# A change to a kernel

A Trainium2 kernel in raw Bass. Each change is traced through the code before it is run; then its result is given, and at the end why.

## The inputs

From the reference program:

~~~python
D_MODEL = 1024
BATCH = 1
SEQ = 1024
DEPTH = 1
CHUNK = 64
QBLOCK = 128
EPS = 1e-6
GLA_HEADS = 4
GLA_DK = 64
GLA_DV = 128
GLA_GATE_RANK = 16
GLA_GATE_NORMALIZER = 16.0
GLA_LOG_GATE_MIN = -1.0
MLA_HEADS = 8
MLA_Q_RANK = 256
MLA_KV_RANK = 128
MLA_NOPE = 64
MLA_ROPE = 32
MLA_V = 64
ROPE_BASE = 10000.0
GLA_QK_W = GLA_HEADS * GLA_DK
GLA_V_W = GLA_HEADS * GLA_DV
D_PROJ = 2 * GLA_QK_W + 2 * GLA_V_W + GLA_GATE_RANK + MLA_Q_RANK + MLA_KV_RANK + MLA_ROPE
D_MIX = GLA_V_W + MLA_HEADS * MLA_V
D_FF = 4 * D_MODEL
kernel_name = 'hymba_gla_mla_sqrelu_chunk_causal'
_drawn_inputs = setup_inputs
def setup_inputs(seed: int = 0) -> dict:
    key = jax.random.key(seed)
    ks = jax.random.split(key, 20)
    f32 = jnp.float32
    def w(k, shape, fan_in):
        return jax.random.normal(k, shape, f32) * fan_in ** -0.5
    def gain(k, shape):
        return 1.0 + 0.05 * jax.random.normal(k, shape, f32)
    x = jax.random.normal(ks[0], (BATCH, SEQ, D_MODEL), f32)
    offset = jax.random.randint(ks[1], (BATCH, 1), 0, 64, dtype=jnp.int32) * CHUNK
    positions = (offset + jnp.arange(SEQ, dtype=jnp.int32)[None, :]).astype(jnp.int32)
    return {
        'x': x,
        'positions': positions,
        'attn_norm': gain(ks[2], (DEPTH, D_MODEL)),
        'w_in': w(ks[3], (DEPTH, D_MODEL, D_PROJ), D_MODEL),
        'w_gate_up': w(ks[4], (DEPTH, GLA_GATE_RANK, GLA_QK_W), GLA_GATE_RANK),
        'b_gate': 0.1 * jax.random.normal(ks[5], (DEPTH, GLA_QK_W), f32),
        'gla_out_norm': gain(ks[6], (DEPTH, GLA_DV)),
        'q_a_norm': gain(ks[7], (DEPTH, MLA_Q_RANK)),
        'w_uq': w(ks[8], (DEPTH, MLA_Q_RANK, MLA_HEADS * (MLA_NOPE + MLA_ROPE)), MLA_Q_RANK),
        'kv_a_norm': gain(ks[9], (DEPTH, MLA_KV_RANK)),
        'w_ukv': w(ks[10], (DEPTH, MLA_KV_RANK, MLA_HEADS * (MLA_NOPE + MLA_V)), MLA_KV_RANK),
        'q_head_norm': gain(ks[11], (DEPTH, MLA_NOPE + MLA_ROPE)),
        'k_head_norm': gain(ks[12], (DEPTH, MLA_NOPE + MLA_ROPE)),
        'w_out': w(ks[13], (DEPTH, D_MIX, D_MODEL), D_MIX),
        'mlp_norm': gain(ks[14], (DEPTH, D_MODEL)),
        'w_up': w(ks[15], (DEPTH, D_MODEL, D_FF), D_MODEL),
        'w_down': w(ks[16], (DEPTH, D_FF, D_MODEL), D_FF),
    }
def setup_inputs(seed=0):
    import zlib
    import numpy as np
    out = dict(_drawn_inputs(seed))
    spreads = {}
    factors = {'b_gate': 15.71,
     'q_a_norm': 8.0,
     'kv_a_norm': 7.91,
     'q_head_norm': 8.0,
     'k_head_norm': 8.0,
     'w_gate_up': 7.217,
     'gla_out_norm': 8.0,
     'mlp_norm': 4.596}
    for name, (base, spread) in spreads.items():
        noise = np.random.default_rng([zlib.crc32(name.encode()), seed]).standard_normal(out[name].shape)
        drawn = base * np.exp(spread * noise) if base else spread * noise
        out[name] = jnp.asarray(drawn.astype(out[name].dtype))
    for name, factor in factors.items():
        out[name] = (out[name] * factor).astype(out[name].dtype)
    return out
~~~

## The kernel

This version passes the check below. Parts that the changes do not touch are left out, as marked.

~~~python
from contextlib import ExitStack
import concourse.bass as bass
from concourse import mybir
F32 = mybir.dt.float32
F32R = mybir.dt.float32r
I32 = mybir.dt.int32
ALU = mybir.AluOpType
ACT = mybir.ActivationFunctionType
AX = mybir.AxisListType
P = 128
T, D, FF = 1024, 1024, 4096
NB = T // P
KT = D // P
W = 512
NH = D // W
# ... lines 16 to 23 left out
ROPE_BASE = 10000.0
SCALE = float(DQK) ** -0.5
MASKED = -1e30
C_QK, C_V, C_GATE, C_G, C_MLA = 0, 512, 1024, 1040, 1552
# ... lines 28 to 34 stand in the diff
UG = FF // W
UP_RING = 3
UW = W // 2
KP = KT // 2
# ... lines 39 to 41 left out
XORD = (0, 1, 4, 2, 5, 3, 6, 7)
# ... lines 43 to 59 left out
def layer(nc, x, positions, attn_norm, w_in, w_gate_up, b_gate, gla_out_norm, q_a_norm, w_uq,
# ... lines 61 to 68 left out
    with ctx:
        ctx.enter_context(nc.allow_non_contiguous_dma(reason="gains and positions of a few KB, laid by partition"))
        def sem(name):
            return ctx.enter_context(nc.semaphore(name))
        base = -(-nc.sbuf_base // 64) * 64
        KB = 1024
        def at(name, shape, offset, dt=F32):
            return nc.alloc_sbuf_tensor_at(name, shape, dt, offset=base + offset)
        A, B, X, E, RAW, GB, C = 0, 64 * KB, 128 * KB, 160 * KB, 192 * KB, 200 * KB, 204 * KB
        a_hi = at("a_hi", [P, 2, KT, W], A, F32R)
# ... lines 79 to 84 stand in the diff
        wi_lo = at("wi_lo", [P, SLICES, W], B + 20 * KB, F32R)
        zqkT = [at(f"zqkT{half}", [P, 2 * GT, W], (112 - 8 * half) * KB) for half in range(2)]
        g_cum = at("g_cum", [P, GT, T], 120 * KB)
        zgateT = at("zgateT", [GR, T], 124 * KB)
# ... lines 89 to 109 left out
        zm = at("zm", [P, NB, ZM], 174 * KB)
# ... lines 111 to 132 left out
        xs = at("xs", [P, NB, D], X)
        xn2 = at("xn2", [P, 2, D], E + 24 * KB)
# ... lines 135 to 159 left out
        x2_d = nc.dram_tensor("x_mid", (NB, P, D), F32, kind="Internal").ap()
# ... lines 161 to 169 left out
        ident = small("ident", [P, P])
        causal = small("causal", [P, P], I32)
        ones = small("ones", [P, P])
# ... lines 173 to 192 left out
        ps = ctx.enter_context(nc.psum_tensor("ps", [P, 8, W], F32))
        def bank4(n, parts=P):
            return ps[0:parts, n, :].rearrange("p (h c) -> p h c", c=P)
# ... lines 196 to 198 left out
            return zqkT[c // 4][:, GT:2 * GT, c % 4 * P:(c % 4 + 1) * P]
        def a_block(tile, k, b):
            return tile[:, b // 4, k, b % 4 * P:(b % 4 + 1) * P]
# ... lines 202 to 207 stand in the diff
        whi_done, wlo_done, wlo_done2 = sem("whi_done"), sem("wlo_done"), sem("wlo_done2")
        mla_hi, mla_lo, clo_done = sem("mla_hi"), sem("mla_lo"), sem("clo_done")
        ssq_ready, rstd_ready, xn_ready = sem("ssq_ready"), sem("rstd_ready"), sem("xn_ready")
        xT_ready, ahi_done, alo_done = sem("xT_ready"), sem("ahi_done"), sem("alo_done")
        z_ready, z_out = sem("z_ready"), sem("z_out")
# ... lines 213 to 243 left out
        keep_stored, pairs_ready = [sem(f"keep_stored{n}") for n in range(2)], sem("pairs_ready")
        s1_in, l_in = ([sem(f"{name}{n}") for n in range(4)] for name in ("s1_in", "l_in"))
        d_sum, dlhi_done, drhi_done, dllo_done, drlo_done = (sem(name) for name in
# ... lines 247 to 255 stand in the diff
            return raw_first[:, k - RING, :] if own_place(q, k) else raw[:, k % RING, :]
        def raw_landed(q, k):
            if own_place(q, k):
                return first_in, 32 * (KT - RING)
            return raw_in[k % RING], 32 + 16 * (2 * (q - 1) + k // RING + 1 if q else 0)
# ... lines 261 to 293 left out
        def up_factor(product):
# ... lines 295 to 297 left out
            half, ks = {P1: (0, slice(0, KP)), P2: (0, slice(KP, KT)), P5: (1, slice(0, KP)), P3: (1, slice(KP, KT))}[product]
            return a_hi[:, half, ks, :], a_lo[:, half, ks, :]
        def t_place(n, b):
            cols = slice((b - NB // 2) * P, (b - NB // 2 + 1) * P)
            if n == 0:
                return a_hi[:, 1, 0:KP, cols], a_lo[:, 1, 0:KP, cols]
# ... lines 304 to 353 left out
        def scores_at(i):
            first, n = score_banks(i)[0], len(score_banks(i))
            return ps[:, first:first + n, :].rearrange("p a n -> p (a n)")
# ... lines 357 to 370 left out
            return None
        @block.sync
        def _(sp):
# ... lines 374 to 379 stand in the diff
                    piece(0, k, w_in_d[k, :, C_MLA:C_MLA + MLA_W])
                    sp.dma_start(raw_tile(0, k)[:, MLA_W:ZM],
                                 w_in_d[k, :, C_GATE:C_GATE + GR]).then_inc(raw_landed(0, k)[0], 16)
# ... lines 383 to 385 left out
            sp.dma_start(x0[:, 0, 0:W], x_d[0, :, 0:W]).then_inc(x_in[0], 16)
# ... lines 387 to 405 left out
            def stores(s):
# ... lines 407 to 412 left out
                if b is not None:
# ... lines 414 to 416 left out
                if b is not None:
                    blk = slice(b * P, (b + 1) * P)
# ... lines 419 to 422 left out
                if s == HEADS_T_AT[-1]:
# ... lines 424 to 427 left out
                    for n in range(2):
                        half = slice(n * NB // 2, (n + 1) * NB // 2)
                        sp.dma_start(m_v[:, half, :], v_d[half].rearrange("b p n -> p b n")).then_inc(v_in[n], 16)
                    queries(1)
            for q in range(IN_GROUPS):
                if q + 1 < IN_GROUPS:
                    for k in range(RING + 2):
                        in_piece(q + 1, k)
                if q == 0:
                    sp.wait_ge(alo_done, 2 * NB)
# ... lines 438 to 440 left out
                if q + 1 < IN_GROUPS:
                    for k in range(RING + 2, KT):
# ... lines 443 to 445 left out
                else:
                    for k in range(RING):
# ... lines 448 to 453 left out
            sp.wait_ge(z_ready, NB * IN_GROUPS)
# ... lines 455 to 460 left out
            for k in range(RING, KT):
                piece(IN_GROUPS, k, w_out_d[0, row_tile(IN_GROUPS, k)])
            sp.wait_ge(pv_done, len(STEPS) // 2)
            sp.dma_start(gain[:, :], mlp_norm[0].partition_broadcast(P)).then_inc(gain_in, 16)
            for i in range(2):
                for b in range(4 * i, 4 * i + 4):
                    sp.dma_start(xs[:, XPOS[b], :], x_d[b]).then_inc(x_in[b], 16)
                for k in range(RING * i, RING * i + RING):
# ... lines 469 to 472 left out
            sp.wait_ge(z_ready, NB * (IN_GROUPS + 1))
# ... lines 474 to 477 left out
            sp.wait_ge(z_ready, NB * Q_UP)
# ... lines 479 to 561 left out
            def result_out(half, n, last_pass):
                for k in range(4):
                    b, cols = 4 * half + k, slice(n * W, (n + 1) * W)
# ... lines 565 to 576 left out
        def _(pool):
            steps = [0]
            def step(ins):
                steps[0] += 1
                ins.then_inc(pool_step, 1)
                pool.wait_ge(pool_step, steps[0])
            def rsqrt(dst, src, n, ready):
                step(pool.tensor_scalar(dst, src, 1.0 / n, EPS, ALU.mult, ALU.add))
                pool.tensor_tensor(dst, dst, minus_half[:, 0:dst.shape[-1]], ALU.pow).then_inc(ready, 1)
            def low_part(q, k):
                pool.wait_ge(whi_done, KT * q + k + 1)
                pool.tensor_tensor(w_lo[q % 2][:, row_tile(q, k), :], raw_tile(q, k), w_hi[q % 2][:, row_tile(q, k), :].bitcast(F32),
                                   ALU.subtract).then_inc(wlo_done, 1)
            def in_low_part(q, k):
                width = ZM if q == 0 else W
                n = KT * q + k
                pool.wait_ge(whi_done, n + 1)
                pool.tensor_tensor(wi_lo[:, n % SLICES, 0:width], raw_tile(q, k)[:, 0:width],
                                   wi_hi[:, n % SLICES, 0:width].bitcast(F32), ALU.subtract).then_inc(wlo_done, 1)
# ... lines 596 to 601 stand in the diff
            step(pool.memset(minus_half[:, :], -0.5))
            x_rstd(0)
            x_rstd(1)
            pool.dma_start(places[:, :], positions[0].rearrange("(b p) -> p b", p=P)).then_inc(consts_in, 16)
# ... lines 606 to 611 left out
            step(pool.memset(causal[:, :], 1))
            step(pool.affine_select(out=causal[:, :], in_=causal[:, :], compare_op=ALU.is_ge, fill=0.0,
                                    base=0, pattern=[[1, P]], channel_multiplier=-1))
# ... lines 615 to 621 stand in the diff
            pool.dma_start(gqk[:, 1, :], k_head_norm[0].partition_broadcast(P)).then_inc(phase_in, 16)
            pool.dma_start(hg[0:NOPE, 0:1], q_head_norm[0, 0:NOPE].unsqueeze(1)).then_inc(phase_in, 16)
            pool.dma_start(hg[0:NOPE, 1:2], k_head_norm[0, 0:NOPE].unsqueeze(1)).then_inc(phase_in, 16)
            pool.dma_start(gn[:, :], gla_out_norm[0].partition_broadcast(P)).then_inc(phase_in, 16)
            pool.dma_start(wgate[:, :], w_gate_up[0]).then_inc(phase_in, 16)
            def behind(s):
                if s == NB - 1:
                    pool.wait_ge(phase_in, 96)
                    pool.tensor_scalar(hg[:, 0:1], hg[:, 0:1], SCALE, None, ALU.mult).then_inc(gqk_ready, 1)
                b = prep(s, LATENT_SUMS)
                if b is not None:
                    pool.wait_ge(c_ss_ready, 2 * b + 2)
                    rsqrt(c_rs[:, b, :], c_ss[:, b, :], 1.0, c_rs_ready)
                b = prep(s, LATENTS_T)
                if b is not None:
                    if b >= 2:
                        pool.wait_ge(headT_ready, 2 * (b - 1))
                    else:
                        pool.wait_ge(alo_done, 2 * NB)
                    pool.wait_ge(z_out, b + 1)
                    pool.tensor_copy(m_qk[:, b % 2, MH:2 * MH, NOPE:DQK],
                                     zm[:, b, QR + KVR:MLA_W].unsqueeze(1).broadcast_to([P, MH, ROPE])).then_inc(kpe_ready, 1)
                b = prep(s, HEAD_SUMS)
                if b is not None:
                    pool.wait_ge(h_ss_ready, b + 1)
                    rsqrt(h_rs[:, :], h_ss[:, :], 1.0, h_rs_ready)
            pool.wait_ge(wlo_done, KT)
            for q in range(IN_GROUPS):
                for b in range(NB):
# ... lines 651 to 654 left out
                    behind(NB * q + b)
# ... lines 656 to 699 left out
            for pos in range(NB):
# ... lines 701 to 703 left out
                rsqrt(rstd[:, 1, pos:pos + 1], ssq[:, 1, pos:pos + 1], D, rstd_ready)
# ... lines 705 to 721 left out
        def _(act):
            steps = [0]
            def step(ins):
                steps[0] += 1
                ins.then_inc(act_step, 1)
                act.wait_ge(act_step, steps[0])
            def copy(dst, src, scale=1.0):
                return act.activation(dst, src, ACT.Copy, scale=scale)
            def in_high_part(q, k):
                width = ZM if q == 0 else W
                n = KT * q + k
                act.wait_ge(*raw_landed(q, k))
                if n >= SLICES:
                    q0, k0 = divmod(n - SLICES, KT)
                    if k0 == KT - 1:
                        act.wait_ge(z_ready, NB * (q0 + 1))
                    else:
                        act.wait_ge(slice_free, (KT - 1) * q0 + k0 + 1)
                copy(wi_hi[:, n % SLICES, 0:width], raw_tile(q, k)[:, 0:width]).then_inc(whi_done, 1)
            def high_part(q, k):
                act.wait_ge(*raw_landed(q, k))
                copy(w_hi[q % 2][:, row_tile(q, k), :], raw_tile(q, k)).then_inc(whi_done, 1)
            def square_x(r, b):
                if NB * r + b:
                    act.wait_ge(ssq_ready, NB * r + b)
                if r and b >= 2:
                    act.wait_ge(xT_ready, 2 * (NB + b - 1))
# ... lines 749 to 759 stand in the diff
                act.wait_ge(x_in[b], x_landed(b, 1))
                square_x(0, b)
            def behind(s):
                b = heads_T(s)
                if b is not None:
# ... lines 765 to 769 left out
                    copy(q_stage[:, 0:4, :], bank4(4, DQK), hg[0:DQK, 0:1])
                    copy(q_stage[:, 4:8, :], bank4(5, DQK), hg[0:DQK, 0:1]).then_inc(qT_out, 1)
                b = prep(s, LATENT_SUMS)
                if b is not None:
# ... lines 774 to 780 left out
                if b is not None:
                    if b == 0:
                        act.wait_ge(alo_done, 2 * NB)
                        act.wait_ge(consts_in, 64)
                    act.wait_ge(cT_ready, b + 1)
                    for i in range(3):
                        last = copy(c_hi[:, i, :], ps[:, 3, i * P:(i + 1) * P], ga[:, i:i + 1])
                    last.then_inc(cT_out, 1)
                if s == GATE_T:
                    act.wait_ge(gateT_ready, 1)
                    for i in range(2):
                        copy(zgateT[:, i * W:(i + 1) * W], ps[0:GR, 5 + i, :]).then_inc(gateT_out, 1)
                b = prep(s, HEADS)
                if b is not None:
# ... lines 795 to 798 left out
                    for i in range(2):
                        copy(qk[:, 4 * i:4 * i + 4, :], ps[:, 4 + i, 0:4 * DQK].rearrange("p (h d) -> p h d", d=DQK))
                    for i in range(2):
                        h = 4 * i
                        kv = bank4(6 + i)
                        copy(qk[:, MH + h:MH + h + 4, 0:NOPE], kv[:, :, 0:NOPE])
                        last = copy(v_stage[:, h * MV:(h + 4) * MV].rearrange("p (h d) -> p h d", d=MV), kv[:, :, NOPE:NOPE + MV])
# ... lines 806 to 815 left out
                if s == LOGITS + 1:
                    act.wait_ge(logit_out, 2 * GT)
                    step(act.activation(g_cum[:, :, :], g_cum[:, :, :], ACT.Exp, scale=-1.0))
# ... lines 819 to 842 stand in the diff
                if b == NB - 1:
                    for k in range(2, KT):
# ... lines 845 to 850 stand in the diff
                for b in range(NB):
                    if q == 2:
                        act.wait_ge(z_ready, NB * q + b + 1)
                        if b >= 1:
                            act.wait_ge(z_out, NB * q + b)
                        act.activation(tanh_g[:, :], ps[:, (NB * q + b) % 3, :], ACT.Tanh, scale=0.5).then_inc(tanh_ready, 1)
                    if q + 1 < IN_GROUPS and b in (0, NB - 1):
                        for k in range(0, 2) if b == 0 else range(2, KT):
                            in_high_part(q + 1, k)
                    behind(NB * q + b)
# ... lines 861 to 872 left out
            def gla_mix_hi(c):
                act.wait_ge(ogT_ready, c + 1)
                copy(a_block(a_hi, slice(0, GH), c), bank4(7)).then_inc(g_mix_hi, 1)
            def gla(c, n):
                if n == 2 and c >= 1:
                    gla_mix_hi(c - 1)
                if n == 4 and c + 1 < NB:
                    act.wait_ge(keT_ready, c + 1)
                    act.wait_ge(sc_ready, 2 * c + 2)
                    copy(ke_tok[:, :], ps[:, 7, 2 * P:4 * P]).then_inc(keT_out, 1)
                if n == 6 and c + 1 < NB:
                    gla_exps(c + 1)
                if n == 7:
# ... lines 886 to 888 left out
                    act.activation(osq[:, :, :], bank4(7), ACT.Square).then_inc(osq_ready, 1)
# ... lines 890 to 897 left out
            def pT_copy(i):
                if by_scalar(i):
# ... lines 900 to 902 left out
                    copy(m_pT[:, i % 3, 0:n, :], bank4(bank)[:, 0:n, :]).then_inc(pT_out, 1)
            def mla_mix_hi(p, half):
                act.wait_ge(pv_done, 8 * p + 4 * half + 4)
                copy(a_hi[:, half, GH + p, :], ps[:, 6, :]).then_inc(m_mix_hi, 1)
# ... lines 907 to 935 left out
            act.wait_ge(z_ready, NB * (IN_GROUPS + 1))
            def x_high(pos):
                b = XORD[pos]
                for j in range(2):
                    half = slice(KP * j, KP * j + KP)
                    act.wait_ge(xT_ready, 2 * (NB + pos) + j + 1)
                    if not late(pos):
                        copy((x11_own, x21_own)[j][:, :, b * P:(b + 1) * P], bank4(xt_bank(pos, j))).then_inc(x_own_out, 1)
                    elif j == 0:
# ... lines 945 to 947 left out
                        copy(t_new[1][:, :, :], bank4(xt_bank(pos, j))).then_inc(x12_out, 1)
                        continue
                    copy(a_block(a_hi, half, b), bank4(xt_bank(pos, j))).then_inc(ahi_done, 1)
            def t_high(pos, which):
                for n in which:
                    act.wait_ge(t_ready, 4 * late_before(pos) + n + 1)
                    copy(t_place(n, XORD[pos])[0], t_new[n][:, :, :]).then_inc(thi_done, 1)
            def up_high(g, product):
                n = turn_of(g, product)
                if n < UP_RING:
                    act.wait_ge(x2_stored[n], 32)
                    act.wait_ge(xn_ready, NB + 2 * n + 2)
# ... lines 960 to 966 left out
                copy(ua_hi[n % UP_RING][:, :, :], up_source(g, product)).then_inc(uhi_done, 1)
            def first_parts(g, product):
                for i in range(2):
                    act.wait_ge(part_ready, 2 * turn_of(g, product) + i + 1)
                    if product == P1:
                        if g >= 2:
                            act.wait_ge(stage_ready, 6 * (g - 2) + 3 + 2 * i)
                        copy(u_two[:, g % 2, i, :], ps[:, up_bank(g, P1, i), :]).then_inc(p1_out, 1)
                    else:
                        if g >= 1:
                            act.wait_ge(stage_ready, 6 * (g - 1) + 4 + 2 * i)
                        copy(p_five[:, i, :], ps[:, up_bank(g, P5, i), :]).then_inc(p5_out, 1)
            def first_squares(g):
                for i in range(2):
# ... lines 981 to 987 left out
                    step(act.activation(to, ps[:, up_bank(g, P2, i), :], ACT.Relu))
# ... lines 989 to 1017 left out
            for t in range(D_STEPS):
# ... lines 1019 to 1030 left out
                copy(slot(dl_hi, t), left_source(t)).then_inc(dlhi_done, 1)
# ... lines 1032 to 1037 left out
                copy(slot(dr_hi, t), right_source(t)).then_inc(drhi_done, 1)
        @block.vector
        def _(dve):
            steps = [0]
            def step(ins):
                steps[0] += 1
                ins.then_inc(dve_step, 1)
                dve.wait_ge(dve_step, steps[0])
            def stt(out_, in0, scalar, in1, op0, op1):
                return dve.scalar_tensor_tensor(out=out_, in0=in0, scalar=scalar, in1=in1, op0=op0, op1=op1)
# ... lines 1048 to 1059 stand in the diff
                dve.wait_ge(const_ready, FREQ)
                step(dve.tensor_copy(rk[:, :, 0], places[:, :]))
                for i in range(1, HALF):
                    last = dve.tensor_scalar(rk[:, :, i], rk[:, :, 0], freq[:, i:i + 1], None, ALU.mult)
                step(last)
            def rotary_angles():
                for table, quarter in ((sin, 0.0), (cos, 0.25)):
                    step(dve.tensor_scalar(table[:, :, :], rk[:, :, :], 1.0 / TWO_PI, quarter, ALU.mult, ALU.add))
                    step(dve.tensor_scalar(table[:, :, :], table[:, :, :], ROUND, -ROUND, ALU.add, ALU.add))
                    step(stt(rt[:, :, :], table[:, :, :], -TWO_PI_A, rk[:, :, :], ALU.mult, ALU.add))
                    step(stt(rt[:, :, :], table[:, :, :], -TWO_PI_B, rt[:, :, :], ALU.mult, ALU.add))
                    step(stt(rt[:, :, :], table[:, :, :], -TWO_PI_C, rt[:, :, :], ALU.mult, ALU.add))
                    step(dve.tensor_scalar(rt[:, :, :], rt[:, :, :], quarter * TWO_PI, PI_SAFE, ALU.add, ALU.min))
# ... lines 1073 to 1075 left out
                    else:
                        step(last)
            def rotary_tables():
# ... lines 1079 to 1086 left out
                step(last)
            def tile_out(s):
                q, b = divmod(s, NB)
                dve.wait_ge(z_ready, s + 1)
                tile = ps[:, s % 3, :]
# ... lines 1092 to 1094 left out
                if q == 0:
                    dve.tensor_copy(zm[:, b, :], tile[:, 0:ZM]).then_inc(z_out, 1)
                elif q == 1:
                    dve.tensor_copy(z_stage[:, n % 2, :], tile).then_inc(z_out, 1)
                elif q == 2:
                    dve.wait_ge(phase_in, 96)
                    dve.wait_ge(tanh_ready, b + 1)
                    step(stt(z_stage[:, n % 2, :], tanh_g[:, :], 1.0, tile, ALU.add, ALU.mult))
# ... lines 1103 to 1108 left out
            def head_norms(b):
                qk = m_qk[:, b % 2, :, :]
                dve.wait_ge(h_rs_ready, b + 1)
                step(dve.tensor_tensor(qk, qk, h_rs[:, :].unsqueeze(2).broadcast_to([P, 2 * MH, DQK]), ALU.mult))
# ... lines 1113 to 1118 left out
                step(last)
                dve.tensor_tensor(pair[:, :, 0, :], m_rc[:, :, 0, :], m_rs[:, :, 1, :], ALU.subtract)
                dve.tensor_tensor(pair[:, :, 1, :], m_rs[:, :, 0, :], m_rc[:, :, 1, :], ALU.add).then_inc(qk_ready, 1)
            def gate_sums(t):
                dve.wait_ge(softplus_ready, 1)
                if t == 0:
                    dve.wait_ge(const_ready, ONES)
                step(dve.tensor_scalar(g_cum[:, t, :], g_cum[:, t, :], -1.0 / GATE_NORM, LOG_GATE_MIN, ALU.mult, ALU.max))
                for b in range(NB):
                    blk = slice(b * P, (b + 1) * P)
                    last = dve.tensor_tensor_scan(g_cum[:, t, blk], ones[:, :], g_cum[:, t, blk], 0.0, ALU.mult, ALU.add)
                last.then_inc(cum_ready, 1)
            def behind(s):
                b = heads_T(s)
                if b is not None:
                    dve.wait_ge(headT_ready, 2 * b + 2)
                    if b >= 1:
                        dve.wait_ge(heads_stored, 32 * b)
                    if b == 0:
                        dve.wait_ge(gqk_ready, 1)
                    dve.tensor_scalar(k_stage[:, 0:4, :], bank4(6, DQK), hg[0:DQK, 1:2], None, ALU.mult)
                    dve.tensor_scalar(k_stage[:, 4:8, :], bank4(7, DQK), hg[0:DQK, 1:2], None, ALU.mult).then_inc(kT_out, 1)
                b = prep(s, LATENTS)
                if b is not None:
                    dve.wait_ge(c_rs_ready, b + 1)
                    dve.tensor_scalar(zm[:, b, 0:QR], zm[:, b, 0:QR], c_rs[:, b, 0:1], None, ALU.mult)
                    dve.tensor_scalar(zm[:, b, QR:QR + KVR], zm[:, b, QR:QR + KVR], c_rs[:, b, 1:2], None,
                                      ALU.mult).then_inc(c_ready, 1)
                if s == LOGITS:
                    for n in range(2 * GT):
                        t, i = n // 2, n % 2
                        dve.wait_ge(logit_ready, n + 1)
                        dve.tensor_scalar(g_cum[:, t, i * W:(i + 1) * W], ps[:, 4 + n, :], bg[:, t:t + 1], LEAST_LOGIT,
                                          ALU.add, ALU.max).then_inc(logit_out, 1)
                if s - GATE_SUMS in range(GT):
                    gate_sums(s - GATE_SUMS)
                b = prep(s, LATENTS_T)
                if b is not None:
                    dve.wait_ge(cT_out, b + 1)
                    for i in range(3):
                        last = stt(c_lo[i][:, :], ps[:, 3, i * P:(i + 1) * P], ga[:, i:i + 1], c_hi[:, i, :].bitcast(F32),
                                   ALU.mult, ALU.subtract)
                    last.then_inc(clo_done, 1)
                b = prep(s, HEAD_SUMS)
                if b is not None:
                    dve.wait_ge(sq_ready, b + 1)
                    if b >= 1:
                        dve.wait_ge(h_rs_ready, b)
                    dve.tensor_reduce(h_ss[:, :], m_sq[:, :, :], AX.X, ALU.add).then_inc(h_ss_ready, 1)
                if s == NB + 2:
                    rotary_tables()
                b = prep(s, HEAD_NORMS)
                if b is not None:
                    head_norms(b)
            def first_low_part(k):
                dve.wait_ge(whi_done, k + 1)
                dve.tensor_tensor(wi_lo[:, k, 0:ZM], raw_tile(0, k)[:, 0:ZM], wi_hi[:, k, 0:ZM].bitcast(F32),
                                  ALU.subtract).then_inc(wlo_done, 1)
            def in_low_parts(q):
                for k in range(KT):
                    n = KT * q + k
                    if low_by_vector(n):
# ... lines 1181 to 1201 stand in the diff
                behind(b)
                if b == NB - 2:
                    rotary_turns()
# ... lines 1205 to 1209 left out
            for s in range(NB, NB * IN_GROUPS - 1):
# ... lines 1211 to 1213 left out
                behind(s)
# ... lines 1215 to 1229 left out
            def gla_mask(c, odd):
# ... lines 1231 to 1235 left out
                dve.copy_predicated(sc[:, odd::2, :], causal[:, :].unsqueeze(1).broadcast_to([P, GT, P]),
                                    bank4(7)[:, 0:GT, :]).then_inc(sc_ready, 1)
            def gla_state(c):
# ... lines 1239 to 1243 left out
                for t in range(GT):
                    for s in range(2):
                        rows = slice(s * GDK, (s + 1) * GDK)
                        kv = ps[rows, 7, (2 * t + s) * GDV:(2 * t + s + 1) * GDV]
                        own = slice(s * GDV, (s + 1) * GDV)
# ... lines 1249 to 1256 left out
            def gla_out(c):
# ... lines 1258 to 1261 left out
                for h in range(GH):
                    last = stt(og[:, h, :], bank4(7)[:, h, :], g_rs[:, h:h + 1], zg[:, c % 2, h * GDV:(h + 1) * GDV], ALU.mult, ALU.mult)
                last.then_inc(og_ready, 1)
            def gla_lo(c):
                heads = slice(0, GH)
                dve.wait_ge(g_mix_hi, c + 1)
                dve.tensor_tensor(a_block(a_lo, heads, c), bank4(7), a_block(a_hi, heads, c).bitcast(F32),
# ... lines 1269 to 1281 left out
            def row_max(i):
# ... lines 1283 to 1286 left out
                step(dve.memset(s[0:CHUNK, nk - CHUNK:nk], MASKED))
# ... lines 1288 to 1293 left out
            def pT_copy(i):
                if by_vector(i):
# ... lines 1296 to 1298 left out
                    dve.tensor_copy(m_pT[:, i % 3, first:b + 1, :], bank4(bank)[:, 0:b + 1 - first, :]).then_inc(pT_out2, 1)
            def mla_mix_lo(p, half):
                dve.wait_ge(m_mix_hi, 2 * p + half + 1)
                dve.tensor_tensor(a_lo[:, half, GH + p, :], ps[:, 6, :], a_hi[:, half, GH + p, :].bitcast(F32),
# ... lines 1303 to 1326 left out
            def residual(n, pos):
                m = NB * (IN_GROUPS + n) + pos
                b = XORD[pos] if n else pos
                dve.wait_ge(z_ready, m + 1)
# ... lines 1331 to 1333 left out
                dve.tensor_tensor(xh, ps[:, m % 4, :], xh, ALU.add).then_inc(z_out, 1)
            def tt(out_, in0, in1, op):
                return dve.tensor_tensor(out_, in0, in1, op)
            def x_low(pos):
                b = XORD[pos]
                for j in range(2):
                    four = slice(KP * j, KP * j + KP)
                    dve.wait_ge(ahi_done, 2 * NB + 2 * pos - late_before(pos) + j + 1)
                    last = tt(a_block(a_lo, four, b), bank4(xt_bank(pos, j)), a_block(a_hi, four, b).bitcast(F32), ALU.subtract)
# ... lines 1343 to 1346 left out
            def t_one(pos):
                b, n = XORD[pos], late_before(pos)
                x12, x22 = bank4(xt_bank(pos, 0)), bank4(xt_bank(pos, 1))
# ... lines 1350 to 1352 left out
                dve.wait_ge(ahi_done, 2 * NB + 2 * pos - n + 1)
# ... lines 1354 to 1358 left out
            def x22_low(pos):
                b, four = XORD[pos], slice(KP, KT)
                tt(a_block(a_lo, four, b), bank4(xt_bank(pos, 1)), a_block(a_hi, four, b).bitcast(F32),
# ... lines 1362 to 1391 left out
            dve.wait_ge(gain_in, 32)
            def norm_two(pos):
                norm_x(1, pos, xs, xn2[:, pos % 2, :])
# ... lines 1395 to 1425 left out
            def squared(to, src):
                stt(to, src, 0.0, src, ALU.max, ALU.mult).then_inc(stage_ready, 1)
            def summed(to, in0, in1):
                step(tt(to, in0, in1, ALU.add))
                squared(to, to)
            def made(g, product, i):
                dve.wait_ge(part_ready, 2 * turn_of(g, product) + i + 1)
                return ps[:, up_bank(g, product, i), :]
# ... lines 1434 to 1504 left out
            def add_result(n, k):
                dve.wait_ge(tile_done, 16 * n + 12 + k + 1)
                for half, cols in ADDED_TO[PASSES[n]]:
# ... lines 1508 to 1511 left out
                    last = tt(y, ps[:, 4 * (n % 2) + k, :], y, ALU.add)
# ... lines 1513 to 1526 left out
        def _(pe):
            def mm(dst, lhsT, rhs, start, stop, onto=False):
                return pe.matmul(dst, lhsT, rhs, start=start, stop=stop, skip_group_check=onto)
            def split_product(dst, hi, lo, rhs_hi, rhs_lo, first, last, onto=False):
# ... lines 1531 to 1556 stand in the diff
                        half, i = divmod(b, 2 * GT)
                        cols = slice(i * P, (i + 1) * P)
                        last = split_product(ps[:, n % 3, :], wi_hi[:, w, cols], wi_lo[:, w, cols],
                                             a_hi[:, half, k, :], a_lo[:, half, k, :], k == 0, k == KT - 1)
                        continue
                    last = split_product(ps[:, n % 3, 0:width], a_block(a_hi, k, b), a_block(a_lo, k, b),
                                         wi_hi[:, w, 0:width], wi_lo[:, w, 0:width], k == 0, k == KT - 1)
                    if b == NB - 1 and k < KT - 1:
                        last.then_inc(slice_free, 1)
                last.then_inc(z_ready, 1)
            def project(q, pos, between=None):
# ... lines 1568 to 1572 left out
                for k in range(KT):
                    if between is not None and k == KT - 2:
                        between()
# ... lines 1576 to 1582 left out
                    last = split_product(ps[:, n % 4, :], a_block(a_hi, tile, b), a_block(a_lo, tile, b),
                                         w_hi[q % 2][:, tile, :], w_lo[q % 2][:, tile, :], k == 0, k == KT - 1)
                last.then_inc(z_ready, 1)
            def behind(s):
                b = heads_T(s)
                if b is not None:
# ... lines 1589 to 1593 left out
                    for i in range(2 * MH):
                        last = pe.transpose(bank4(4 + i // 4, DQK)[:, i % 4, :], m_qk[:, b % 2, i, :], ident[:, :])
# ... lines 1596 to 1598 left out
                if b is not None:
# ... lines 1600 to 1602 left out
                    for i in range(3):
                        last = pe.transpose(ps[:, 3, i * P:(i + 1) * P], zm[:, b, i * P:(i + 1) * P], ident[:, :])
                    last.then_inc(cT_ready, 1)
                b = prep(s, HEADS)
                if b is not None:
# ... lines 1608 to 1615 left out
                    for j in range(2):
                        cols = slice(4 * j * DQK, 4 * (j + 1) * DQK)
                        for i in range(QR // P):
                            split_product(ps[:, 4 + j, 0:4 * DQK], c_hi[:, i, :], c_lo[i][:, :], m_uq_hi[:, i, cols],
                                          m_uq_lo[:, i, cols], i == 0, i == QR // P - 1)
                    for j in range(2):
                        cols = slice(j * W, (j + 1) * W)
                        last = split_product(ps[:, 6 + j, :], c_hi[:, 2, :], c_lo[2][:, :], m_ukv_hi[:, cols],
                                             m_ukv_lo[:, cols], True, True)
                    last.then_inc(qkv_ready, 1)
                if s == GATE_T:
                    pe.wait_ge(z_out, NB)
                    pe.wait_ge(alo_done, 2 * NB)
                    pe.wait_ge(ssq_ready, NB)
                    for b in range(NB):
                        last = pe.transpose(bank4(5 + b // 4, GR)[:, b % 4, :], zm[:, b, MLA_W:ZM], ident[:, :])
                    last.then_inc(gateT_ready, 1)
                if s == LOGITS:
                    pe.wait_ge(qkv_out, 1)
                    pe.wait_ge(phase_in, 96)
                    for n in range(2 * GT):
                        t, i = n // 2, n % 2
# ... lines 1638 to 1650 stand in the diff
                behind(n)
            def gla_scores(c, odd):
                rows = slice(odd * GDK, (odd + 1) * GDK)
                for t in range(GT):
                    last = mm(bank4(7)[:, t, :], g_ks[rows, c % 2, t, :], g_qs[rows, c % 2, t, :], True, True)
                last.then_inc(scT_ready, 1)
            def gla(c, n):
                if n == 2 and c >= 1:
                    pe.wait_ge(og_ready, c)
                    for h in range(GH):
                        last = pe.transpose(bank4(7)[:, h, :], og[:, h, :], ident[:, :])
# ... lines 1662 to 1667 left out
                if n == 4:
                    pe.wait_ge(sc_ready, 2 * c + 1)
                    if c + 1 < NB:
                        pe.wait_ge(ke_ready, c + 1)
                        for t in range(GT):
                            last = pe.transpose(bank4(7)[:, GT + t, :], g_ke[:, c % 2, t, :], ident[:, :])
                        last.then_inc(keT_ready, 1)
                    gla_scores(c, 1)
                if n == 5 and c + 1 < NB:
                    pe.wait_ge(keT_out, c + 1)
                    pe.wait_ge(z_in[c % 2], 32 * (c // 2 + 1))
                    for h in range(GH):
                        rows = slice(h % 2 * GDK, (h % 2 + 1) * GDK)
                        last = mm(bank4(7)[rows, h, :], ke_tok[:, h * GDK:(h + 1) * GDK],
                                  zv[:, c % 2, h * GDV:(h + 1) * GDV], True, True)
                    last.then_inc(kv_ready, 1)
                if n == 7:
# ... lines 1685 to 1689 left out
                    for t in range(GT):
                        mm(ps[:, 7, 2 * t * GDV:2 * (t + 1) * GDV], g_qf[:, c % 2, t, :], state[:, c % 2, t, :],
                           True, False)
                        for h in (2 * t, 2 * t + 1):
                            last = mm(bank4(7)[:, h, :], sc[:, h, :], zv[:, c % 2, h * GDV:(h + 1) * GDV],
                                      False, h % 2 == 1)
                    last.then_inc(o_ready, 1)
            def scores(i):
# ... lines 1698 to 1700 left out
                if before is not None:
# ... lines 1702 to 1710 left out
                for c in range(0, nk, W):
                    n = min(W, nk - c)
                    last = mm(scores_at(i)[:, c:c + n], m_qT[i // UNIT % 2][:, h % 2, b % 4 * P:(b % 4 + 1) * P],
# ... lines 1714 to 1720 left out
            def p_transposes(i):
# ... lines 1722 to 1729 left out
                for c in range(b + 1):
                    bank = 4 + (i % 2 if short else c // 4)
                    last = pe.transpose(bank4(bank)[:, c % 4, :], m_p[i % 3][:, c * P:(c + 1) * P], ident[:, :])
# ... lines 1733 to 1735 left out
            def values(j):
# ... lines 1737 to 1744 left out
                for c in range(b + 1):
                    for s in range(2):
                        last = mm(ps[s * MV:(s + 1) * MV, 6, b % 4 * P:(b % 4 + 1) * P],
# ... lines 1748 to 1753 left out
            in_project(IN_GROUPS - 1, NB - 1)
# ... lines 1755 to 1770 left out
            def norm_T2(pos):
                pe.wait_ge(xn_ready, NB + pos + 1)
# ... lines 1773 to 1777 left out
                for j in range(2):
                    for i in range(4):
                        k = 4 * j + i
                        last = pe.transpose(bank4(xt_bank(pos, j))[:, i, :], xn2[:, pos % 2, k * P:(k + 1) * P], ident[:, :])
                    last.then_inc(xT_ready, 1)
# ... lines 1783 to 1872 left out
~~~

## The check

Each version is built for the chip and then run in the instruction-level simulator with its race detector on. The run must end, and the outputs must be finite and agree with the reference within bounds. A version can fail by a data race, a semaphore race, a deadlock, NaN or inf, wrong values, a read of memory that it has not written, or a refusal by the build. The simulator fills memory that was never written with NaN and refuses most reads of bytes that still belong to an earlier tile. The race detector takes semaphore waits and drains, with what follows from them, as order. Queue order serves between TensorE's matmuls and transposes, except in the row-tile case below; on another engine it does not order a compute instruction's write after an earlier compute instruction's read, whatever the distance. It also counts as data races, when nothing orders them, two engines on one PSUM bank and 32-partition quadrant, reads included; two matmuls from different row tiles of one tiling mode into one bank and quadrant; and two Pool instructions in which different Q7 cores both read or both write the same 16 partitions, the cores being counted from each operand's start partition. A wait on an engine's compute instruction covers its earlier compute instructions. Most reads of SBUF or PSUM bytes last written under another tensor's name are refused, padding included.

## Change 1, to the kernel above

~~~diff
--- before.py
+++ after.py
@@ -28,7 +28,7 @@
 MLA_W = QR + KVR + ROPE
 ZM = MLA_W + GR
 RING = 4
-FIRST_PRODUCTS = 32
+FIRST_PRODUCTS = 8, 14
 SLICES = 10
 FT = W // P
 IN_GROUPS, OUT_GROUPS = 4, NH
@@ -79,6 +79,8 @@
         a_lo = at("a_lo", [P, 2, KT, W], A + 32 * KB, F32R)
         raw = at("raw", [P, RING, W], RAW)
         raw_first = at("raw_first", [P, KT - RING, W], 104 * KB)
+        xT0 = at("xT0", [P, KT, P], 112 * KB)
+        gain_row = at("gain_row", [1, D], 120 * KB)
         x0 = at("x0", [P, NB, D], X)
         gain = at("gain", [P, D], GB)
         wi_hi = at("wi_hi", [P, SLICES, W], B, F32R)
@@ -202,6 +204,7 @@
         x_in = [sem(f"x_in{b}") for b in range(NB)]
         raw_in = [sem(f"raw_in{s}") for s in range(RING)]
         first_in = sem("first_in")
+        gain_ready, x0T_out = sem("gain_ready"), sem("x0T_out")
         gain_in, consts_in, phase_in, mla_w_in = sem("gain_in"), sem("consts_in"), sem("phase_in"), sem("mla_w_in")
         stored = sem("stored")
         const_ready, pool_step, dve_step, act_step = sem("const_ready"), sem("pool_step"), sem("dve_step"), sem("act_step")
@@ -247,9 +250,11 @@
                                                               ("d_sum", "dlhi_done", "drhi_done", "dllo_done", "drlo_done"))
         tile_done, y_out = sem("tile_done"), sem("y_out")
         block = ctx.enter_context(nc.Block())
-        IDENT, FREQ, ONES = 1, 2, 3
+        ONES, IDENT, FREQ = 1, 2, 3
         def x_landed(b, n):
             return 16 * n + 16 * (b == 0)
+        def split_turn(b, j):
+            return 2 * ((b - 1) % NB) + j
         def own_place(q, k):
             return q == 0 and k >= RING
         def raw_tile(q, k):
@@ -374,6 +379,8 @@
             def piece(q, k, src):
                 if q:
                     sp.wait_ge(*low_made(KT * q + k - RING))
+                if q == 1 and k == 0:
+                    sp.wait_ge(z_ready, 1)
                 sp.dma_start(raw_tile(q, k)[:, 0:src.shape[-1]], src).then_inc(raw_landed(q, k)[0], 16)
             def in_piece(q, k):
                 if q == 0:
@@ -596,6 +603,7 @@
             def x_rstd(b):
                 pool.wait_ge(ssq_ready, b + 1)
                 rsqrt(rstd[:, 0, b:b + 1], ssq[:, 0, b:b + 1], D, rstd_ready)
+            pool.memset(ones[:, :], 1.0).then_inc(const_ready, 1)
             step(pool.memset(ident[:, :], 0.0))
             pool.affine_select(out=ident[:, :], in_=ident[:, :], compare_op=ALU.not_equal, fill=1.0, base=0,
                                pattern=[[-1, P]], channel_multiplier=1).then_inc(const_ready, 1)
@@ -615,7 +623,6 @@
             for i in range(HALF):
                 last = pool.memset(freq[:, i:i + 1], float(ROPE_BASE ** (-2.0 * i / ROPE)))
             last.then_inc(const_ready, 1)
-            pool.memset(ones[:, :], 1.0).then_inc(const_ready, 1)
             step(pool.memset(hg[:, :], 1.0))
             pool.wait_ge(xn_ready, NB)
             pool.dma_start(gqk[:, 0, :], q_head_norm[0].partition_broadcast(P)).then_inc(phase_in, 16)
@@ -749,11 +756,14 @@
                 scratch = xn2[:, b % 2, :] if r else ps[:, 6:8, :].rearrange("p a n -> p (a n)")
                 act.activation(scratch, (xs if r else x0)[:, b, :], ACT.Square,
                                accum_out=ssq[:, r, b:b + 1]).then_inc(ssq_ready, 1)
-            def norm_hi(r, b):
+            def norm_hi(b):
                 for j in range(2):
-                    n = 2 * (NB * r + b) + j
-                    act.wait_ge(xT_ready, n + 1)
-                    copy(a_block(a_hi, slice(4 * j, 4 * j + 4), b), bank4(4 + j)).then_inc(ahi_done, 1)
+                    four = slice(4 * j, 4 * j + 4)
+                    if b:
+                        act.wait_ge(xT_ready, 2 * b + j + 1)
+                    else:
+                        act.wait_ge(x0T_out, 2)
+                    copy(a_block(a_hi, four, b), bank4(4 + j) if b else xT0[:, four, :]).then_inc(ahi_done, 1)
             def x_load(b):
                 act.dma_start(x0[:, b, :], x_d[b]).then_inc(x_in[b], 16)
             def x_square(b):
@@ -819,24 +829,27 @@
                 if s == LOGITS + 2:
                     act.activation(g_cum[:, :, :], g_cum[:, :, :], ACT.Ln, bias=1.0).then_inc(softplus_ready, 1)
             act.dma_start(x0[:, 0, W:D], x_d[0, :, W:D]).then_inc(x_in[0], 16)
-            act.dma_start(gain[:, :], attn_norm[0].partition_broadcast(P)).then_inc(gain_in, 16)
+            act.dma_start(gain_row[:, :], attn_norm[0:1, :]).then_inc(gain_in, 16)
             x_load(1)
             x_square(0)
-            for k in range(4):
-                in_high_part(0, k)
+            in_high_part(0, 0)
+            act.wait_ge(xT_ready, 1)
+            copy(xT0[:, 0:4, :], bank4(4)).then_inc(x0T_out, 1)
             x_load(2)
-            norm_hi(0, 0)
             x_square(1)
-            for k in range(4, KT):
+            for k in range(1, KT):
                 in_high_part(0, k)
             x_load(3)
+            norm_hi(1)
             for b in range(NB):
                 if b + 4 < NB:
                     x_load(b + 4)
                 if b + 2 < NB:
                     x_square(b + 2)
-                if b + 1 < NB:
-                    norm_hi(0, b + 1)
+                if 1 <= b < NB - 1:
+                    norm_hi(b + 1)
+                if b == NB - 2:
+                    norm_hi(0)
                 if b == 1:
                     for k in range(2):
                         in_high_part(1, k)
@@ -845,6 +858,7 @@
                         in_high_part(1, k)
                 behind(b)
             act.wait_ge(mla_w_in, 32)
+            act.wait_ge(alo_done, 2 * NB)
             copy(m_uq_hi[:, :, :], m_uq[:, :, :]).then_inc(mla_hi, 1)
             copy(m_ukv_hi[:, :], m_ukv[:, :]).then_inc(mla_hi, 1)
             for q in range(1, IN_GROUPS):
@@ -1048,12 +1062,11 @@
             def norm_x(r, b, src, dst):
                 dve.wait_ge(rstd_ready, NB * r + b + 1)
                 stt(dst, src[:, b, :], rstd[:, r, b:b + 1], gain[:, :], ALU.mult, ALU.mult).then_inc(xn_ready, 1)
-            def norm_lo(r, b):
+            def norm_lo(b):
                 for j in range(2):
-                    n = 2 * (NB * r + b) + j
                     four = slice(4 * j, 4 * j + 4)
-                    dve.wait_ge(ahi_done, n + 1)
-                    dve.tensor_tensor(a_block(a_lo, four, b), bank4(4 + j),
+                    dve.wait_ge(ahi_done, split_turn(b, j) + 1)
+                    dve.tensor_tensor(a_block(a_lo, four, b), bank4(4 + j) if b else xT0[:, four, :],
                                       a_block(a_hi, four, b).bitcast(F32), ALU.subtract).then_inc(alo_done, 1)
             def rotary_turns():
                 dve.wait_ge(consts_in, 64)
@@ -1181,21 +1194,26 @@
                         dve.wait_ge(whi_done, n + 1)
                         dve.tensor_tensor(wi_lo[:, n % SLICES, :], raw_tile(q, k), wi_hi[:, n % SLICES, :].bitcast(F32),
                                           ALU.subtract).then_inc(wlo_done2, 1)
-            dve.wait_ge(gain_in, 16)
+            dve.wait_ge(gain_ready, 1)
+            step(dve.tensor_copy(gain[:, :], ps[:, 0:2, :].rearrange("p a n -> p (a n)")))
             norm_x(0, 0, x0, x0[:, 0, :])
-            for k in range(RING):
+            first_low_part(0)
+            dve.wait_ge(xT_ready, 2)
+            dve.tensor_copy(xT0[:, 4:8, :], bank4(5)).then_inc(x0T_out, 1)
+            first_low_part(1)
+            norm_x(0, 1, x0, x0[:, 1, :])
+            for k in range(2, 6):
                 first_low_part(k)
-            norm_lo(0, 0)
-            for k in range(RING, RING + 2):
-                first_low_part(k)
-            norm_x(0, 1, x0, x0[:, 1, :])
-            for k in range(RING + 2, KT):
+            norm_lo(1)
+            for k in range(6, KT):
                 first_low_part(k)
             for b in range(NB):
                 if b + 2 < NB:
                     norm_x(0, b + 2, x0, x0[:, b + 2, :])
-                if b + 1 < NB:
-                    norm_lo(0, b + 1)
+                if 1 <= b < NB - 1:
+                    norm_lo(b + 1)
+                if b == NB - 2:
+                    norm_lo(0)
                 if b == NB - 1:
                     in_low_parts(1)
                 tile_out(b)
@@ -1531,26 +1549,36 @@
                 mm(dst, hi, rhs_hi, first, False, onto)
                 mm(dst, hi, rhs_lo, False, False, onto)
                 return mm(dst, lo, rhs_hi, False, last, onto)
-            def norm_T(r, b, src):
-                pe.wait_ge(xn_ready, NB * r + b + 1)
+            def norm_T(b):
+                src = x0[:, b, :]
+                pe.wait_ge(xn_ready, b + 1)
                 for j in range(2):
-                    n = 2 * (NB * r + b) + j
-                    if n >= 2:
-                        pe.wait_ge(alo_done, n - 1)
+                    if b >= 2:
+                        pe.wait_ge(alo_done, split_turn(b - 1, j) + 1)
                     for i in range(4):
                         last = pe.transpose(bank4(4 + j)[:, i, :], src[:, (4 * j + i) * P:(4 * j + i + 1) * P], ident[:, :])
                     last.then_inc(xT_ready, 1)
+            def first_tile():
+                pe.wait_ge(x0T_out, 2)
+                for k in range(KT):
+                    if k == KT - 3:
+                        norm_T(1)
+                    pe.wait_ge(*raw_landed(0, k))
+                    last = mm(ps[:, 0, 0:ZM], xT0[:, k, :], raw_tile(0, k)[:, 0:ZM], k == 0, k == KT - 1)
+                last.then_inc(z_ready, 1)
             def in_project(q, b, between=None):
                 n = NB * q + b
                 width = ZM if q == 0 else W
                 if n >= 3:
                     pe.wait_ge(z_out, n - 2)
                 for k in range(KT):
-                    if between is not None and k == KT - 2:
+                    if between is not None and k == KT - 3:
                         between()
                     if q == 0 and k % 4 == 0:
-                        pe.wait_ge(alo_done, 2 * b + k // 4 + 1)
-                    if b == 0:
+                        pe.wait_ge(alo_done, split_turn(b, k // 4) + 1)
+                    if n == NB and k == 0:
+                        pe.wait_ge(alo_done, 2 * NB)
+                    if b == (q == 0):
                         pe.wait_ge(*low_made(KT * q + k))
                     w = (KT * q + k) % SLICES
                     if q == IN_GROUPS - 1:
@@ -1638,13 +1666,21 @@
                         mm(ps[:, 4 + n, :], wgate[:, t * P:(t + 1) * P], zgateT[:, i * W:(i + 1) * W],
                            True, True).then_inc(logit_ready, 1)
             pe.wait_ge(const_ready, IDENT)
-            for n in range(FIRST_PRODUCTS):
+            for n in range(FIRST_PRODUCTS[0]):
                 pe.transpose(ps[:, 3, 0:P], ident[:, :], ident[:, :])
-            norm_T(0, 0, x0[:, 0, :])
-            for b in range(NB):
-                if 1 <= b < NB - 1:
-                    norm_T(0, b + 1, x0[:, b + 1, :])
-                in_project(0, b, (lambda: norm_T(0, 1, x0[:, 1, :])) if b == 0 else None)
+            pe.wait_ge(gain_in, 16)
+            for j in range(2):
+                last = mm(ps[:, j, :], ones[0:1, :], gain_row[0:1, j * W:(j + 1) * W], True, True)
+            last.then_inc(gain_ready, 1)
+            for n in range(FIRST_PRODUCTS[1]):
+                pe.transpose(ps[:, 3, 0:P], ident[:, :], ident[:, :])
+            norm_T(0)
+            first_tile()
+            behind(0)
+            for b in range(1, NB):
+                if 2 <= b < NB - 1:
+                    norm_T(b + 1)
+                in_project(0, b, (lambda: norm_T(2)) if b == 1 else None)
                 behind(b)
             for n in range(NB, NB * IN_GROUPS - 1):
                 in_project(*divmod(n, NB))
~~~

### Trace

1. The hunks in order.
- `FIRST_PRODUCTS` becomes a pair.
- `xT0` takes 4 KiB at 112 KB, `gain_row` one partition at 120 KB.
- Semaphores `gain_ready` and `x0T_out` are new.
- `ONES, IDENT, FREQ = 1, 2, 3`; `split_turn` is new.
- `piece` adds a `z_ready` wait at q=1, k=0.
- Pool's `ones` memset moves first.
- ACT: `norm_hi` takes block 0 from `xT0`; the gain load is one row; block 0 is split last; the `m_uq_hi` copies wait `alo_done` 16.
- DVE: `norm_lo` likewise; gain is copied from banks 0 and 1; `xT0[4:8]` comes from bank 5.
- PE: `norm_T` waits change; `first_tile` is new; `in_project` has new waits; the start broadcasts gain by matmul.

2. Constants. Pool increments `const_ready` at ones, then at ident's `affine_select`, then at freq. These give 1, 2, 3. The ident select follows a `step` wait that also covers the ones memset. PE waits for `IDENT` = 2, so both `ones` and `ident` are ready. DVE's `ONES` and `FREQ` waits still match.

3. Gain. ACT's DMA fills `gain_row` and brings `gain_in` to 16; PE waits for 16. The two matmuls have K=1, M=128, N=512, one into bank 0 and one into bank 1, each exactly one bank. The Trainium skill's PSUM page puts the limit at one bank per matmul, and it is kept. `gain_ready` sits on the second matmul, and TensorE completes matmuls in order. DVE copies 1024 columns into `gain` under `step`, so `norm_x` reads finished bytes. The later `gain_in` 32 still adds up: 16 here and 16 from `mlp_norm`, whose DMA follows `pv_done`.

4. Do banks 0 and 1 get overwritten while DVE reads them? `first_tile` starts with `pe.wait_ge(x0T_out, 2)`. One of those two increments is DVE's `xT0[:, 4:8, :]` copy, issued after the stepped gain copy. Bank 1 is next written by n=1, later still. The PE filler transposes touch bank 3 only.

5. Building `xT0`. `norm_T(0)` raises `xT_ready` to 1 (bank 4) and 2 (bank 5). ACT waits 1 and reads bank 4; DVE waits 2 and reads bank 5. The halves of `xT0` are disjoint. `first_tile` reads both only after 2. `norm_T(1)` has no `alo_done` wait now; it is called at k=5 inside `first_tile`, behind the same `x0T_out` 2, so both readers of banks 4 and 5 are finished.

6. Operands of `first_tile`. `xT0[:, k, :]` is F32 [128,128], and `raw_tile(0, k)[:, 0:432]` is F32; ZM = 416 + 16 = 432. Each k has its landed wait: `raw_in[k]` 32 from two DMAs for k<4, and `first_in` 128 for the four others, 8 DMAs of 16. The product is a plain fp32 one, no less accurate than the three-term split.

7. Is `raw` recycled beneath PE's read? The q=1, k=0 piece waits `z_ready` 1, set by the last matmul of `first_tile`. Later pieces follow on the same sequencer after that wait. `low_made(4)` covers the DVE low reads. Pieces of q=0 are issued without waits, so z_ready 1 does not depend on the waiting ones.

8. Split order. ACT issues `norm_hi(1)`, then at b=1..6 `norm_hi(2..7)`, then at b=6 `norm_hi(0)`. DVE uses the same order. `split_turn` gives b=1: 0,1; b=4: 6,7; b=7: 12,13; b=0: 14,15. The `ahi_done` waits are therefore 1,2 / 7,8 / 13,14 / 15,16, matching. `xT_ready` waits stay in transpose order 2b+j+1: for b=1, 3 and 4; for b=7, 15 and 16.

9. Bank reuse in `norm_T`. For b=2 the waits are `alo_done` 1 and 2, meaning block 1's low parts are done, which themselves follow the high copies. For b=7 they are 11 and 12, block 6. No early overwrite.

10. `in_project`. At q=0, b=1: `alo_done` 1 at k=0, 2 at k=4; `norm_T(2)` at k=5 comes after both. `b == (q == 0)` is b==1 for q=0 and b==0 otherwise, so low parts are waited at the first split tile of each group. At n=8, `alo_done` 16 covers block 0 of `a_hi` and `a_lo`, first read there. Later q=0 tiles never read block 0. n=3 reuses bank 0 after `z_out` 1.

11. Deadlock at the start? ACT: square(0), high(0), wait xT_ready 1. That needs xn_ready 1, which needs rstd 1 and gain; Pool's x_rstd(0) needs only ssq 1. ACT then squares 1, enabling rstd 2. DVE: low(0), xT_ready 2, low(1), norm_x(1), lows 2..5, then norm_lo(1) waits `ahi_done`. ACT reaches norm_hi(1) after eight high parts, which wait only on DMA, and PE's `norm_T(1)` needs xn_ready 2, already issued before norm_lo(1). No circle.

12. Middle and end. At DVE b=0, norm_x(2) precedes tile_out(0), so PE's norm_T(2) is fed. At b=1, norm_lo(2) waits ahi 3 from ACT b=1, which waits xT_ready 5 from inside in_project(0,1). ACT's in_high_part(1,0..1) come after that and wait only for a piece needing z_ready 1. At b=6, norm_x(7) was issued at b=5, norm_T(7) precedes in_project(0,6), and both split-0 calls precede tile_out(6) and ACT `behind(6)`. Waiters on `alo_done` 16 are satisfied in the same iteration as before.

13. Lifetime of `xT0`, 112 to 116 KB. It sits above `raw_first` (104 to 112 KB) and `wi_lo` (84 to 104 KB), and overlaps `zqkT0`, written in group 3. `norm_lo(0)`'s read of ACT's half is covered by ahi_done 15, which follows x0T_out 2, so DVE's half is too. `m_uq_hi`'s and `m_ukv_hi`'s addresses are left out; the added `alo_done` 16 wait before those copies orders them after the last read. `gain_row` overlaps `g_cum`, written only from LOGITS on, far after its matmuls. Other tenants of these bytes are in left-out lines.

14. ACT's squares use banks 6 and 7 as scratch, untouched by the new code. The two extra semaphores cannot be totalled from printed lines; nothing printed points to a refusal.

15. Weighing. No printed line yields a fault. The riskiest access is `norm_T(1)` overwriting banks 4 and 5 without an `alo_done` wait, closed by `pe.wait_ge(x0T_out, 2)`; next is the long life of `xT0`, with its unseen neighbours. The forecast is that the version passes.

Verdict before the run: it passes the check (chance of passing: 82 in 100).

### Result

The version passed the check. It also gave the right result on a Trainium2 chip.

## Why change 1 passed

A near version failed with a data race:

~~~text
RaceCondition: Single-core race (core 0)
READ(gain_56) without proper synchronization with prior op WRITE(gain_56) which is DVE instruction #1, but this READ is only synchronized with DVE instructions through #0.
Prior Instruction I-3782 : DVE TensorCopy wait:S[gain_ready]>=1 out=[dt.float32@gain_56_set:[[1024, 128], [1, 1024]]] in=[dt.float32@ps_set:[[4096, 128], [1, 1024]]] 
[cut]
~~~

From that version to this one:

~~~diff
--- before.py
+++ after.py
@@ -1196,5 +1196,5 @@
                                           ALU.subtract).then_inc(wlo_done2, 1)
             dve.wait_ge(gain_ready, 1)
-            dve.tensor_copy(gain[:, :], ps[:, 0:2, :].rearrange("p a n -> p (a n)"))
+            step(dve.tensor_copy(gain[:, :], ps[:, 0:2, :].rearrange("p a n -> p (a n)")))
             norm_x(0, 0, x0, x0[:, 0, :])
             first_low_part(0)
~~~

The easiest place to break is the new gain path. The one-row load is spread by two matmuls into banks 0 and 1, and the vector engine itself then writes `gain`. The next vector instruction, `norm_x(0, 0, x0, x0[:, 0, :])`, reads `gain[:, :]`. Its wait on `rstd_ready` covers Pool's work, not the copy, and `gain_ready` covers the matmuls. Only `step(...)` around `dve.tensor_copy(gain[:, :], ...)` adds an increment of `dve_step` and a wait for it.

The near version drops exactly that wrapper. Its message names the write: I-3782, DVE TensorCopy waiting `S[gain_ready]>=1`, DVE instruction #1, while the READ is synchronized only through #0. The reading instruction is cut off; it is likely the first `norm_x`.

The deciding rule comes from the message and from the Trainium skill's VectorE page: a vector instruction that reads what the previous one wrote, with no explicit drain between the two, needs a semaphore, because the per-op DRAIN does not make it safe.

That page's stale cases are a `[P,1]` statistic and the tail of a tile. This read starts at the front of a 1024-column tile, so harm on a chip is unclear and was not run.

The other new reuse, `norm_T(1)` into banks 4 and 5, holds through `pe.wait_ge(x0T_out, 2)`, which counts both readers.

The trace in hindsight. The forecast was right. Step 3 decided it: "DVE copies 1024 columns into `gain` under `step`, so `norm_x` reads finished bytes" is the very point that the near version fails. Steps 4 and 5 close banks 0, 1, 4 and 5 through `x0T_out` 2. Recounted: `first_in` 4 × 32 = 128, `split_turn(6, j) + 1` = 11 and 12, and `xT0` at 112 to 116 KB. Step 15 ranks `norm_T(1)` as riskiest and does not list the gain read again. Step 13 rests on left-out lines for the writer of `zqkT0` and for the places of `m_uq_hi` and `m_ukv_hi`, and step 14 leaves the semaphore total open; the passing run settles these doubts for the checker.

To carry over. When a tile that a DMA used to fill is now written by the same vector engine that reads it next, check for a wait or an explicit drain between the two that covers the writer's own completion; waits on other engines' inputs that do not themselves follow the write do not supply it.
